# A change to a kernel

A Trainium2 kernel in Tile. Each change is traced through the code before it is run; then its result is given, and at the end why.

## The inputs

From the reference program:

~~~python
D_MODEL = 1024
BATCH = 1
SEQ = 256
DEPTH = 2
GRID_W = 64
CTX_LEN = 256
MLA_HEADS = 8
MLA_NOPE = 64
MLA_ROPE = 32
MLA_V = 64
MLA_QK = MLA_NOPE + MLA_ROPE
MLA_Q_LORA = 384
MLA_KV_LORA = 256
NA_HEADS = 8
NA_HEAD_DIM = 64
NA_WIDTH = NA_HEADS * NA_HEAD_DIM
NA_WIN_ROWS = 8
NA_WIN_COLS = 16
RW_HEADS = 8
RW_HEAD_DIM = 64
RW_WIDTH = RW_HEADS * RW_HEAD_DIM
RW_DECAY_LORA = 64
RW_ICLR_LORA = 64
RW_GATE_LORA = 128
RW_GN_EPS = 64e-5
RW_IN = 3 * RW_WIDTH + 2 * RW_DECAY_LORA + 2 * RW_ICLR_LORA + RW_GATE_LORA
N_BRANCHES = 3
IN_SIZES = (MLA_Q_LORA, MLA_KV_LORA, MLA_ROPE, NA_WIDTH, NA_WIDTH, NA_WIDTH, RW_IN, N_BRANCHES * D_MODEL)
IN_WIDTH = sum(IN_SIZES)
FFN_DENSE = 2816
N_EXPERTS = 8
TOP_K = 2
FFN_EXPERT = 3584
MOE_BLOCK = 128
N_DENSE = (DEPTH + 1) // 2
N_MOE = DEPTH // 2
Q_BLOCK = 128
ROPE_BASE = 10000.0
NORM_EPS = 1e-6
kernel_name = "hybrid_mla_natten_rwkv7_moe_dit_block"
~~~

The reference program's inputs, by name, type and shape:

~~~text
x: float32 [1, 256, 1024]
c: float32 [1, 1024]
ctx: float32 [1, 256, 1024]
c_ctx: float32 [1024]
mod_w: float32 [2, 1024, 6144]
mod_b: float32 [2, 6144]
norm1_g: float32 [2, 1024]
norm2_g: float32 [2, 1024]
w_in: float32 [2, 1024, 7200]
mla_cq_g: float32 [2, 384]
mla_wuq: float32 [2, 384, 768]
mla_ckv_g: float32 [2, 256]
mla_wukv: float32 [2, 256, 1024]
mla_qn_g: float32 [2, 96]
mla_kn_g: float32 [2, 96]
mla_wo: float32 [2, 512, 1024]
na_qn_g: float32 [2, 64]
na_kn_g: float32 [2, 64]
na_rpb: float32 [2, 8, 15, 31]
na_wo: float32 [2, 512, 1024]
rw_mu: float32 [2, 2, 1920]
rw_w0: float32 [2, 2, 512]
rw_w2: float32 [2, 2, 64, 512]
rw_a0: float32 [2, 2, 512]
rw_a2: float32 [2, 2, 64, 512]
rw_g2: float32 [2, 128, 512]
rw_kk: float32 [2, 512]
rw_ka: float32 [2, 512]
rw_rk: float32 [2, 8, 64]
rw_ln_g: float32 [2, 512]
rw_ln_b: float32 [2, 512]
rw_wo: float32 [2, 512, 1024]
w_out: float32 [2, 1024, 1024]
ffn_w1: float32 [1, 1024, 2816]
ffn_w3: float32 [1, 1024, 2816]
ffn_w2: float32 [1, 2816, 1024]
moe_router: float32 [1, 1024, 8]
moe_w1: float32 [1, 8, 1024, 3584]
moe_w3: float32 [1, 8, 1024, 3584]
moe_w2: float32 [1, 8, 3584, 1024]
~~~

## The kernel

This version passes the check below. Parts that the changes do not touch are left out, as marked.

~~~python
import math
from collections import deque
from itertools import chain, cycle
from contextlib import ExitStack, contextmanager
import numpy as np
import concourse.bass as bass
import concourse.tile as tile
from concourse import mybir
F32 = mybir.dt.float32
F32R = mybir.dt.float32r
I32 = mybir.dt.int32
AF = mybir.ActivationFunctionType
OP = mybir.AluOpType
AX = mybir.AxisListType
PSUM = bass.MemoryType.PSUM
D, KT, SEQ, CTX, T = 1024, 8, 256, 256, 512
# ... lines 17 to 45 left out
COLS = {}
# ... lines 47 to 55 left out
for _n, _s in (("id", 128), ("ones", 2), ("sel", 8), ("bd", 128), ("mam", 256), ("scanm", 512), ("tri", 128),
               ("iota", 128), ("lt8", 64), ("rope", 128), ("hs", 34), ("hst", 256), ("fold", 8)):
# ... lines 58 to 61 left out
def consts():
# ... lines 63 to 67 left out
    put("id", np.eye(128))
# ... lines 69 to 88 left out
    hs = np.zeros((128, 34))
    hs[p, 2 + p // 64] = 1.0
    put("hs", hs)
    put("hst", np.tile(np.concatenate([hs[:, 2:], hs[:, :32]]).T, (4, 1)))
# ... lines 93 to 101 left out
def prep(x, c, ctx, c_ctx, mod_w, mod_b, norm1_g, norm2_g, w_in,
# ... lines 103 to 116 left out
        one = np.ones(32, np.float32)
# ... lines 118 to 128 left out
    for l in range(2):
        w = w_in[l].reshape(KT, 128, -1)
        flat.append(np.concatenate([w[:, :, o:o + s].transpose(1, 0, 2).reshape(-1) for _, o, s in WIN]))
# ... lines 132 to 156 left out
class Kern:
    def __init__(s, ctx, tc, I, O, dbg=None):
        s.ctx, s.tc, s.nc, s.I, s.O, s.dbg = ctx, tc, tc.nc, I, O, dbg or {}
# ... lines 160 to 174 left out
        with s.tc.tile_pool(name=name, bufs=1) as sp, s.tc.tile_pool(name="ps" + name, bufs=1, space=PSUM) as pp:
# ... lines 176 to 180 left out
    def t(s, shape, tag, bufs, dt=F32, pool=None):
        s.n += 1
        return (pool or s.sp).tile(shape, dt, name=f"{tag}_{s.n}", tag=tag, bufs=bufs)
# ... lines 184 to 194 left out
    def ps(s, tag="mm"):
        s.n += 1
        pool, n = s.banks[tag]
        return pool.tile([128, 512], F32, name=f"p{tag}_{s.n}", tag="p" + tag, bufs=n)
# ... lines 199 to 201 left out
    def mark(s, label):
        if s.marks is not None:
            i = s.nc.cur_bb.bb.instructions
            s.marks.append((label, i[-1].name if len(i) else "I-0"))
    def c(s, n, w=None):
        o, k = CST[n]
        return s.cst[:, o:o + (w or k)]
    def col(s, l, n, i=0, k=1):
        o, _ = COLS[n]
        return s.cols[l][:, o + i:o + i + k]
    def setup(s, x):
# ... lines 213 to 227 left out
        s.id = s.c("id")
# ... lines 229 to 239 left out
    def split(s, src, k, w, cut=4, eng=None):
# ... lines 241 to 243 left out
        (eng or nc.sync).dma_start(raw, src)
        out = []
        for a in range(0, k, cut):
            b = min(cut, k - a)
            hi = s.wp.tile([128, b, w], F32R, name=f"whi{s.n}_{a}", tag="whi", bufs=3)
            lo = s.wp.tile([128, b, w], F32R, name=f"wlo{s.n}_{a}", tag="wlo", bufs=3)
            nc.scalar.activation(hi, raw[:, a:a + b], AF.Copy)
# ... lines 251 to 253 left out
    def pair(s, full, shape, tag, bufs=1, pool=None, out=None):
        nc = s.nc
        if out is None:
            out = s.t(shape, tag + "h", bufs, F32R, pool), s.t(shape, tag + "l", bufs, F32R, pool)
        hi, lo = out
        nc.scalar.activation(hi, full, AF.Copy)
        nc.vector.tensor_tensor(lo, full, hi.bitcast(F32), OP.subtract)
        return hi, lo
    def mm3(s, out, a, b, first, last):
# ... lines 263 to 265 left out
        nc.tensor.matmul(out, a[1], b[0], start=False, stop=last)
    def modulation(s, l, rounds):
# ... lines 268 to 271 left out
        for r in rounds:
# ... lines 273 to 291 left out
            nc.scalar.activation(row, acc, AF.Copy)
            tp = s.ps(tag="md")
            for q in range(4):
                nc.tensor.matmul(tp[:, 8 * q:8 * q + 8], row[:, 128 * q:128 * q + 128], s.c("sel"), start=(q == 0),
                                 stop=(q == 3), skip_group_check=True)
# ... lines 297 to 304 left out
    def square(s, xk):
# ... lines 306 to 311 left out
        if s.sq_n == KT:
            for tt in range(t0 // 128, 4):
                nc.tensor.matmul(s.sq_p[:, tt:tt + 1], s.sq_acc[:, 128 * tt:128 * tt + 128], s.c("ones", 1),
                                 start=tt == t0 // 128, stop=True, skip_group_check=True)
    def squares_end(s):
        a = s.sq_t0 // 128
        s.rs = s.t([128, 4], "rsx", 2, pool=s.cp)
        s.rstd(s.sq_p[:, a:4], s.rs[:, a:], D)
# ... lines 320 to 322 left out
    def norm_rows(s):
        t0 = s.sq_t0
        rb = s.ps()
        for tt in range(t0 // 128, 4):
            s.nc.tensor.matmul(rb[:, 128 * tt:128 * tt + 128], s.rs[:, tt:tt + 1].to_broadcast([128, 128]), s.id,
                               start=(tt == t0 // 128), stop=True, skip_group_check=True)
        return rb
    def norm_scale(s, l, gain, sc):
        A = s.t([128, 2, KT], "smallA", 2, pool=s.cp)
# ... lines 332 to 337 left out
    def norm(s, l, x, u, A, sh, t0=0):
        nc = s.nc
        rb = s.norm_rows()
        hi, lo = s.big("H", F32R), s.big("L", F32R)
        for k in range(KT):
# ... lines 343 to 351 left out
            else:
# ... lines 353 to 355 left out
                nc.scalar.activation(hi[:, k, t0:], v[:, t0:], AF.Copy)
                (nc.gpsimd if k < 6 else nc.vector).tensor_tensor(lo[:, k, t0:], v[:, t0:], hi[:, k, t0:].bitcast(F32), OP.subtract)
        return hi, lo
    def norm_first(s, x):
# ... lines 360 to 363 left out
        A = s.norm_scale(0, "n1", 1)
        hi, lo = s.big("H", F32R), s.big("L", F32R)
# ... lines 366 to 372 left out
    def norm_last(s, x, rb):
        nc = s.nc
        A = s.A
        F = s.big("H")
# ... lines 377 to 380 left out
    def serve(s, l, t0, extra):
# ... lines 382 to 390 left out
        def part(q):
            if q is None or len(q[2]) == KT:
# ... lines 393 to 396 left out
            nc.scalar.activation(hi, raw[:, k:k + 4], AF.Copy)
# ... lines 398 to 403 left out
        while q is not None:
            name, _, W = q
# ... lines 406 to 420 left out
        for _ in extra:
# ... lines 422 to 426 left out
    def shift(s, l, name, acc, t0):
# ... lines 428 to 430 left out
        nc.scalar.activation(z[:, t0:], acc[:, t0:], AF.Copy, scale=s.zc[l][:, i:i + 1])
# ... lines 432 to 449 left out
        k2 = s.cp.tile([128, 4], F32, name=f"kc2{l}")
        nc.vector.tensor_scalar(k2, s.col(l, "ka", 0, 4), 0.5, None, op0=OP.mult)
        k1 = s.cp.tile([128, 4], F32, name=f"kc1{l}")
        nc.vector.tensor_scalar(k1, k2, -1.0, 1.0, op0=OP.mult, op1=OP.add)
        s.kc1[l], s.kc2[l] = k1, k2
    def rw_common(s, l):
        nc = s.nc
        s.rw_derived(l)
        s.share()
        for tag, n in (("z", 6), ("kk", 2), ("lora", 1), ("kds", 1)):
# ... lines 460 to 468 stand in the diff
    def tmp(s, n=T):
        return s.t([128, n], "t2", 5)
    def rw_front(s, l, f, t0y):
        V, A, PE = s.nc.vector, s.nc.scalar, s.nc.tensor
        k = [s.need(f"k{2 * f + i}") for i in range(2)]
        kk = []
        st = s.ps(tag="rw")
        for i in range(2):
            q = s.t([128, T], "kk", 2)
            V.tensor_scalar(q, k[i], s.col(l, "kk", 2 * f + i), None, op0=OP.mult)
            sq = s.tmp()
            A.activation(sq, q, AF.Square)
            PE.matmul(st[32 * i:32 * i + 32], s.c("hs")[:, 2:], sq, start=True, stop=True)
# ... lines 482 to 488 left out
        for i in range(2):
            p = s.ps(tag="rw")
            PE.matmul(p, s.c("hst", 128)[32 * i:32 * i + 32], rt[32 * i:32 * i + 32], start=True, stop=True)
            V.tensor_tensor(kk[i], kk[i], p, OP.mult)
        v = [s.need(f"v{2 * f + i}") for i in range(2)]
        VN = s.piece(2, 1024 * f, 4, 256)
        for j in range(2):
            p = s.ps(tag="rw")
            for u in range(2):
                for i in range(2):
                    tt = 2 * j + u
                    PE.transpose(p[:, u * 256 + i * 128:u * 256 + i * 128 + 128], v[i][:, tt * 128:tt * 128 + 128], s.id)
            A.activation(VN[:, 2 * j:2 * j + 2, :].rearrange("p a b -> p (a b)"), p, AF.Copy)
            yield 0.5
        r = [s.need(f"r{2 * f + i}") for i in range(2)]
        s.F = k, kk, v, r, VN
    def rw_half(s, l, f, t0y):
        nc, V, A, PE, G = s.nc, s.nc.vector, s.nc.scalar, s.nc.tensor, s.nc.gpsimd
        c8 = lambda a: a.rearrange("p (c t) -> p c t", t=64)
        if not f:
            yield from s.rw_front(l, f, t0y)
        k, kk, v, r, VN = s.F
        KR, BK, bonus = {}, {}, []
        lora = s.t([128, 2, 256], "lora", 1)
        nc.sync.dma_start(lora, s.I["lora"][l, :, 0:2, 256 * f:256 * f + 256])
# ... lines 514 to 520 stand in the diff
            for d in range(2):
                KR[d, i] = kr = KRt[:, 2 * i + d]
                BK[d, i] = bk = BKt[:, 2 * i + d]
                acc = s.ps(tag="rw")
                PE.matmul(acc, lora[64 * d:64 * d + 64, 0, i * 128:i * 128 + 128], s.wd[64 * d:64 * d + 64, :], start=True,
                          stop=True)
                lw = s.tmp()
                A.activation(lw, acc, AF.Tanh, bias=s.h0[l][:, 4 * d + hp:4 * d + hp + 1], scale=0.5)
                acc2 = s.ps(tag="rw")
                PE.matmul(acc2, lora[64 * d:64 * d + 64, 1, i * 128:i * 128 + 128], s.ad[64 * d:64 * d + 64, :], start=True,
                          stop=True)
                ta = s.tmp()
                A.activation(ta, acc2, AF.Tanh, bias=s.h0[l][:, 8 + 4 * d + hp:9 + 4 * d + hp], scale=0.5)
                V.tensor_scalar(lw, lw, -0.5 * DEC, -0.5 * DEC, op0=OP.mult, op1=OP.add)
                cum = s.tmp()
                V.tensor_tensor_scan(cum, s.c("scanm"), lw, 0.0, OP.mult, OP.add)
                if d:
                    V.tensor_tensor(lw, lw, cum, OP.subtract)
                    V.tensor_tensor(c8(lw), c8(lw), c8(cum)[:, :, 63:64].to_broadcast([128, 8, 64]), OP.add)
                    cum = lw
                P, iP = s.tmp(), s.tmp()
                A.activation(P, cum, AF.Exp)
# ... lines 543 to 549 stand in the diff
                    V.tensor_tensor(kr[:, :, 0, 1:64], q8[:, :, 1:64], P8[:, :, 0:63], OP.mult)
                e = 63 - e
                V.tensor_copy(kr[:, :, 0, e:e + 1], q8[:, :, e:e + 1])
                c0 = t0y // 64
# ... lines 554 to 564 stand in the diff
                    kd0 = kd
                yield s.W["prep"]
            u = s.tmp()
            V.scalar_tensor_tensor(u[:, t0y:], kd0[:, t0y:], s.col(l, "rk", hp), r[i][:, t0y:], op0=OP.mult, op1=OP.mult)
            pb = s.ps(tag="rw")
            PE.matmul(pb[:, t0y:], s.c("bd"), u[:, t0y:], start=True, stop=True)
            bn = s.t([128, T], "bonus", 2)
            V.tensor_tensor(bn[:, t0y:], pb[:, t0y:], v[i][:, t0y:], OP.mult)
            bonus.append(bn)
        if not f:
            s.todo[:0] = ["k2", "k3", "v2", "v3", "r2", "r3"]
        AB = s.piece(1, 0, 32, 64)
        for q in range(4):
            i, hh = divmod(q, 2)
            p = s.ps(tag="rw")
# ... lines 580 to 588 stand in the diff
        for g in range(4):
            b = g % 2
            sl = slice(32 * g, 32 * g + 32)
            V.transpose(X[sl].rearrange("p r c -> p c r"), AB[sl, :, 32 * b:32 * b + 32].rearrange("p i c -> p c i"))
        V.memset(X.rearrange("p r c -> p (r c)")[:, 0:1024:33], 1.0)
        pr = s.piece(2, 2048, 1024)
        for t in range(2, 32):
            w = pr[:, 0:t * t].rearrange("p (j q) -> p j q", j=t)
            V.tensor_tensor(w, X[:, t:t + 1, 0:t].to_broadcast([128, t, t]), X[:, 0:t, 0:t].rearrange("p q j -> p j q"), OP.mult)
            V.tensor_reduce(X[:, t, 0:t], w, AX.X, OP.add)
            yield s.W["inv"] * (0.4 + t * t / 480.0)
        TT = s.piece(1, 2048, 32, 64)
        s.nc.gpsimd.memset(TT[32:64, :, 0:32], 0.0)
        s.nc.gpsimd.memset(TT[64:96, :, 32:64], 0.0)
        NT = s.piece(2, 1024 * (3 if f else 1), 32, 32)
        for g in range(4):
            d, b = divmod(g, 2)
            sl = slice(32 * g, 32 * g + 32)
            view = (X[sl], X[sl].rearrange("p r c -> p c r"))
            V.transpose(TT[sl, :, 32 * b:32 * b + 32].rearrange("p i c -> p c i"), view[d])
            if b == d:
                V.transpose(NT[sl].rearrange("p i c -> p c i"), view[1 - d])
        W = s.piece(2, 2048, 32, 32)
        for j in range(2):
            p = s.ps(tag="rw")
            for q in range(16):
                i = 16 * j + q
                o = slice(32 * q, 32 * q + 32)
                PE.matmul(p[0:32, o], AB[32:64, i, 0:32], TT[32:64, i, 32:64], start=(q == 0), stop=(q == 15), skip_group_check=True)
                PE.matmul(p[64:96, o], AB[96:128, i, 0:32], NT[96:128, i, :], start=(q == 0), stop=(q == 15), skip_group_check=True)
            A.activation(W[0:32, 16 * j:16 * j + 16, :].rearrange("p a b -> p (a b)"), p[0:32], AF.Copy)
            V.tensor_copy(W[64:96, 16 * j:16 * j + 16, :].rearrange("p a b -> p (a b)"), p[64:96])
            p = s.ps(tag="rw")
            for q in range(16):
                i = 16 * j + q
                o = slice(32 * q, 32 * q + 32)
                PE.matmul(p[0:32, o], NT[0:32, i, :], W[0:32, i, :], start=(q == 0), stop=(q == 15), skip_group_check=True)
                PE.matmul(p[96:128, o], W[64:96, i, :], TT[64:96, i, 0:32], start=(q == 0), stop=(q == 15), skip_group_check=True)
            yield s.W["merge"]
            A.activation(TT[0:32, 16 * j:16 * j + 16, 32:64], p[0:32].rearrange("p (a b) -> p a b", b=32), AF.Copy)
            V.tensor_copy(TT[96:128, 16 * j:16 * j + 16, 0:32], p[96:128].rearrange("p (a b) -> p a b", b=32))
        Y = s.piece(2, 1024 * old, 4, 256)
        HO = [slice(0, 64), slice(64, 128)]
        chunk = lambda n: (n, 3 - n if n < 4 else 11 - n)
        width = lambda n: 128 if 64 * n >= t0y else 64
        def inner(n, st):
            ch, wd = chunk(n), width(n)
            p = [s.ps(tag="rw") for _ in range(2)]
            for i in range(2):
                for d in range(2):
                    o = (2 * i + d) * wd
                    for hh in range(2):
                        PE.matmul(p[hh][:, o:o + wd], BK[d, i][HO[hh], ch[d]].rearrange("p a b -> p (a b)"),
                                  KR[d, i][HO[hh], ch[d]].rearrange("p a b -> p (a b)")[:, :wd], start=(o == 0), stop=(o == 3 * wd),
                                  skip_group_check=True)
            for hh in range(2):
                st["am", hh] = p[hh]
        def mask(n, hh, st):
            wd = width(n)
            am = s.t([128, 2, 2, 128], "am", 4)
# ... lines 649 to 668 stand in the diff
            for i in range(2):
                for d in range(2):
                    o = (2 * i + d) * 128
# ... lines 672 to 760 stand in the diff
                w = next(front, None)
                if w:
                    yield w * s.W["front"]
        for w in front:
            yield w * s.W["front"]
        s.R = dict(Y=Y, bonus=bonus)
    def rw_out(s, l, f, R, t0):
        nc, V, A, PE = s.nc, s.nc.vector, s.nc.scalar, s.nc.tensor
        a = t0 // 128
        n = 4 - a
        y = R["Y"].rearrange("p a (h v) -> p (a h) v", h=4)[:, 4 * a:]
        g = 4 * n
        st = s.t([128, 3, 16], "gst", 2)
        V.tensor_reduce(st[:, 0, :g], y, AX.X, OP.add)
        V.tensor_scalar(st[:, 0, :g], st[:, 0, :g], 1.0 / 64, None, op0=OP.mult)
        V.tensor_tensor(y, y, st[:, 0, :g].unsqueeze(2).to_broadcast([128, g, 64]), OP.subtract)
# ... lines 777 to 781 left out
        V.tensor_tensor(y, y, st[:, 2, :g].unsqueeze(2).to_broadcast([128, g, 64]), OP.mult)
        for i in range(2):
            hp = 2 * f + i
            p = s.ps(tag="rw")
            for tt in range(a, 4):
                PE.transpose(p[:, 128 * tt:128 * tt + 128], R["Y"][:, tt, 128 * i:128 * i + 128], s.id)
            yt = s.tmp()
            V.tensor_scalar(yt[:, t0:], p[:, t0:], s.col(l, "lng", hp), s.col(l, "lnb", hp), op0=OP.mult, op1=OP.add)
            V.tensor_tensor(yt[:, t0:], yt[:, t0:], R["bonus"][i][:, t0:], OP.add)
            pg = s.ps(tag="rw")
# ... lines 792 to 801 left out
    def spill(s, l, name, acc, w, t0, func=AF.Copy, scale=1.0):
        st = s.t([128, T], "stage", 2, pool=s.so)
        s.nc.scalar.activation(st[:w, t0:], acc[:w, t0:], func, scale=scale)
        s.store(l, name, st, w, t0, s.nc.scalar)
    def store(s, l, name, st, w=128, t0=0, eng=None):
# ... lines 807 to 813 left out
    def token_rstd(s, p, col, sqs, n, t0, out):
        nc = s.nc
        first = True
        for i, sq in enumerate(sqs):
            for tt in range(t0 // 128, 4):
                nc.tensor.matmul(p[:, col + tt:col + tt + 1], sq[:, 128 * tt:128 * tt + 128], s.c("ones", 1), start=first,
                                 stop=True, skip_group_check=True)
# ... lines 821 to 823 left out
    def latent(s, l, name, k, t0):
        nc = s.nc
        P, sqs = [], []
        for i in range(k):
# ... lines 828 to 835 left out
            pr = (s.t([128, T], "yh", 5, F32R), s.t([128, T], "yl", 5, F32R))
            P.append(s.pair(c[:, t0:], None, None, out=(pr[0][:, t0:], pr[1][:, t0:])) and pr)
        rs = s.t([128, 4], "rs4", 2)
        s.token_rstd(s.ps(tag="tp"), 0, sqs, 128 * k, t0, rs)
        return P, rs
    def head96(s, l, N, tt0, which, O):
        nc, V, A, PE = s.nc, s.nc.vector, s.nc.scalar, s.nc.tensor
        rope = s.c("rope").rearrange("p (a c d) -> p a c d", a=2, c=2)
        g = s.qs[l][:96, 0:1] if which == 0 else s.col(l, "kn")[:96, :]
        st = s.t([128, 4, 8], "st8", 2)
# ... lines 846 to 851 left out
        for tt in range(tt0, 4):
            X = N[:, tt]
            V.tensor_tensor(X, X, st[:, tt].unsqueeze(2).to_broadcast([128, 8, 96]), OP.mult)
            tl = X[:, :, 64:96]
            V.tensor_tensor(tl, tl, s.ropeg[:, 32 * which:32 * which + 32].unsqueeze(1).to_broadcast([128, 8, 32]), OP.mult)
            if tt >= 2:
# ... lines 858 to 860 left out
                for f in range(2):
                    for x in range(2):
                        V.tensor_tensor(u[:, :, x, f, :], t4[:, :, x, 1 - f, :],
                                        rope[:, a, 1, 16 * x + 8 * f:16 * x + 8 * f + 8].unsqueeze(1).to_broadcast([128, 8, 8]),
                                        OP.mult)
                V.tensor_tensor(tl, tl, rope[:, a, 0, :].unsqueeze(1).to_broadcast([128, 8, 32]), OP.mult)
                V.tensor_tensor(tl, tl, u.rearrange("p h x f d -> p h (x f d)"), OP.add)
            for j in range(2):
                p = s.ps(tag="tp")
                for h in range(4):
                    PE.transpose(p[:96, 128 * h:128 * h + 128], X[:, 4 * j + h, :], s.id)
                dst = O[:96, 4 * j:4 * j + 4, 128 * tt:128 * tt + 128]
                src = p[:96].rearrange("p (h t) -> p h t", h=4)
                if j:
                    V.tensor_scalar(dst, src, g, None, op0=OP.mult)
                else:
                    A.activation(dst, src, AF.Copy, scale=g)
            yield s.W["h96"]
    def mla_keys(s, l):
        nc, V, A, PE = s.nc, s.nc.vector, s.nc.scalar, s.nc.tensor
# ... lines 881 to 886 left out
        for tt in range(4):
            PE.transpose(p[:, 32 * tt:32 * tt + 32], kr[:32, 128 * tt:128 * tt + 128], s.id[:32, :32])
        for tt in range(4):
            V.tensor_copy(kN[:, tt, :, 64:96], p[:, 32 * tt:32 * tt + 32].unsqueeze(1).to_broadcast([128, 8, 32]))
        for j in range(2):
            W = s.split(s.I["wukv"][l, j], 2, 512, cut=1)
            for tt in range(4):
# ... lines 894 to 898 left out
                A.activation(kN[:, tt, 4 * j:4 * j + 4, 0:64], a4[:, :, 0, :], AF.Copy, scale=rk[:, tt:tt + 1])
# ... lines 900 to 905 left out
    def mla_queries(s, l, t0):
        A = s.nc.scalar
# ... lines 908 to 910 left out
        for j in range(3):
            W = s.split(s.I["wuq"][l, j], 3, 256, cut=2)
            for tt in range(t0 // 128, 4):
# ... lines 914 to 917 left out
                A.activation(qN[:, tt].rearrange("p h d -> p (h d)")[:, 256 * j:256 * j + 256], acc[:, :256], AF.Copy,
                             scale=rq[:, tt:tt + 1])
            yield s.W["mlag"]
        qT = s.big("H")
# ... lines 922 to 927 left out
        V = s.nc.vector
# ... lines 929 to 947 left out
    def na_prep(s, l, t0):
        nc, V, A, PE = s.nc, s.nc.vector, s.nc.scalar, s.nc.tensor
        out = {}
        st = s.ps(tag="tp")
        both = (("nk", 0, s.col(l, "nak")), ("nq", t0, s.qs[l][:, 1:2]))
        for u, (name, a, g) in enumerate(both):
# ... lines 954 to 959 left out
            for i in range(4):
                PE.matmul(st[32 * i:32 * i + 32, a:], s.c("hs")[:, 2 * u:2 * u + 32], sq[i][:, a:], start=(u == 0), stop=True,
                          skip_group_check=True)
        rt = s.t([128, T], "sq", 2)
        A.activation(rt, st, AF.Sqrt, bias=s.bias[EPS], scale=1.0 / 64)
# ... lines 965 to 967 left out
        for u, (name, a, g) in enumerate(both):
            for i in range(4):
                p = s.ps(tag="tp")
                PE.matmul(p[:, a:], s.c("hst")[32 * i:32 * i + 32, 128 - 128 * u:256 - 128 * u], rt[32 * i:32 * i + 32, a:],
# ... lines 972 to 976 left out
        for tt in range(4):
            p = s.ps(tag="tp")
            for i in range(4):
                PE.transpose(p[:, 128 * i:128 * i + 128], vt[i][:, 128 * tt:128 * tt + 128], s.id)
            A.activation(vN[:, tt, :], p, AF.Copy)
# ... lines 982 to 985 left out
    def attend(s, l, br, q, k, vN, t0, bias, ahead=2):
        nc, V, A, PE = s.nc, s.nc.vector, s.nc.scalar, s.nc.tensor
        units = [(2 * p + hh, u) for p in range(4) for u in ([] if t0 else [-1]) + [0, 1] for hh in range(2)]
        st = {}
        def scores(h, u):
            S = s.ps(tag="sc")
            m = s.t([128, 3, 2], "am", 6)
            E = next(s.Es)
            if u < 0:
                for qt in range(2):
                    PE.matmul(S[:, 256 * qt:256 * qt + 256], q(h, 128 * qt, 128 * qt + 128), k(h, 0, 256), start=(qt == 0),
                              stop=True, skip_group_check=True)
# ... lines 998 to 1003 left out
                V.tensor_tensor(E2, E2, m[:, 2, :].unsqueeze(2).to_broadcast([128, 2, 256]), OP.mult)
            else:
                PE.matmul(S, q(h, 256 + 128 * u, 384 + 128 * u), k(h, 0, 512), start=True, stop=True)
                if bias is not None:
# ... lines 1008 to 1014 left out
        def turn(h, u):
            E = st.pop((h, u))
            p = s.ps(tag="tp")
            for kt in range(2 if u < 0 else 4):
                for qt in range(2 if u < 0 else 1):
                    o = (256 * kt + 128 * qt) if u < 0 else 128 * kt
                    i = (256 * qt + 128 * kt) if u < 0 else 128 * kt
                    PE.transpose(p[:, o:o + 128], E[:, i:i + 128], s.id)
            st[h, u, "T"] = PT = next(s.PTs)
            A.activation(PT, p, AF.Copy)
        def values(h, u):
            pr, hh = divmod(h, 2)
            if not hh:
                return
            first = u == (0 if t0 else -1)
            if first:
                st["py"] = s.ps(tag="py")
            py = st["py"]
            PT = [st.pop((h - 1 + b, u, "T")) for b in range(2)]
            n, w, o = (2, 256, 0) if u < 0 else (4, 128, 256 + 128 * u)
            for kt in range(n):
                for b in range(2):
                    PE.matmul(py[64 * b:64 * b + 64, o:o + w], vN[:, kt, 64 * (h - 1 + b):64 * (h + b)], PT[b][:, w * kt:w * kt + w],
                              start=(first and kt == 0), stop=(kt == n - 1), skip_group_check=True)
            if u > 0:
                y = s.t([128, T], "stage", 2, pool=s.so)
                A.activation(y[:, t0:], py[:, t0:], AF.Copy)
                if br == "a" and pr > 1:
                    s.ya[pr] = y
                else:
                    s.store(l, f"y{br}{pr}", y, t0=t0, eng=A)
        n = len(units)
        for i in range(n + ahead + 1):
            if i < n:
                scores(*units[i])
            if i > ahead:
                values(*units[i - ahead - 1])
# ... lines 1052 to 1054 left out
    def merge(s, l, t0, branches):
        V = s.nc.vector
        for br in branches:
            b = "abr".index(br)
            Y = []
            for i in range(4):
                y = s.ya.pop(i) if br == "a" and i > 1 else s.load(l, f"y{br}{i}", "t2", 4, t0)
                pr = (s.t([128, T], "yh", 5, F32R), s.t([128, T], "yl", 5, F32R))
                s.pair(y[:, t0:], None, None, out=(pr[0][:, t0:], pr[1][:, t0:]))
                Y.append(pr)
            for j in range(4):
                W = s.split(s.I["wo"][l, b, j], 4, 256, cut=2)
                for m in range(2):
                    acc = s.ps()
                    for k in range(4):
                        w = (W[k][0][:, 128 * m:128 * m + 128], W[k][1][:, 128 * m:128 * m + 128])
                        s.mm3(acc[:, t0:], w, (Y[k][0][:, t0:], Y[k][1][:, t0:]), k == 0, k == 3)
# ... lines 1072 to 1074 left out
                    if s.mg is None:
# ... lines 1076 to 1083 left out
    def project(s, l, t0):
        nc, V = s.nc, s.nc.vector
        hi, lo = s.big("H", F32R), s.big("X", F32R)
# ... lines 1087 to 1091 left out
        src = s.I["xT"] if l == 0 else s.xd
        for m in range(8):
            nc.sync.dma_start(x[:, m, t0:], src[:, m, t0:])
        s.squares_begin(t0, "tp", ("t2", 4))
        s.lp = s.ps(tag="py")
        for m in range(8):
            W = s.split(s.I["wout"][l, m], KT, 128)
# ... lines 1099 to 1111 left out
    def router_begin(s):
        nc, PE = s.nc, s.nc.tensor
        s.A = s.norm_scale(1, "n2", 4)
        s.rtw = s.t([128, KT, 32], "rtw", 1)
        nc.gpsimd.memset(s.rtw, 0.0)
        nc.vector.tensor_tensor(s.rtw[:, :, :NE], s.router, s.A[:, 0].unsqueeze(2).to_broadcast([128, KT, NE]), OP.mult)
        p = s.ps(tag="tp")
        for k in range(KT):
            PE.matmul(p[:, 0:NE], s.mods[1][:, 0, 24 + k:25 + k].to_broadcast([128, 128]), s.router[:, k], start=(k == 0),
# ... lines 1121 to 1125 left out
    def router_end(s):
        nc = s.nc
        parts = s.t([128, 256], "rtw", 1)
        nc.scalar.activation(parts, s.lp[:, 0:256], AF.Copy)
        p = s.ps(tag="tp")
        for tt in range(2):
            nc.tensor.matmul(p[:, 8 * tt:8 * tt + 8], parts[:, 128 * tt:128 * tt + 128], s.c("fold"), start=(tt == 0), stop=(tt == 1),
                             skip_group_check=True)
        s.lg = s.cp.tile([128, 2, NE], F32, name="lg")
        for tt in range(2):
            nc.vector.scalar_tensor_tensor(s.lg[:, tt], p[:, 8 * tt:8 * tt + 8], s.rs[:, 2 + tt:3 + tt], s.lshift, op0=OP.mult,
# ... lines 1137 to 1142 left out
    def ffn(s, x, first):
        nc, V, A = s.nc, s.nc.vector, s.nc.scalar
        H = []
        s.share()
        for f in range(FT):
            acc = []
            for u in range(2):
                W = s.split(s.I["ffn"][u, f], KT, 128) if f or u else first
# ... lines 1151 to 1160 left out
            H.append(s.pair(g, [128, T], "hid", FT - 12, out=out))
        s.squares_begin(0, "st")
        for m in range(8):
            acc = s.ps()
            for k0 in range(0, FT, 8):
                n = min(8, FT - k0)
                W = s.split(s.I["ffn2"][m, :, k0:k0 + n, :], n, 128)
                for k in range(n):
                    s.mm3(acc, W[k], H[k0 + k], k0 + k == 0, k0 + k == FT - 1)
# ... lines 1170 to 1173 left out
    def route(s):
        nc, V, A, PE = s.nc, s.nc.vector, s.nc.scalar, s.nc.tensor
        lg = s.lg
        mask = [s.t([128, 2, 8], "rmask", 3) for _ in range(2)]
        rank = s.t([128, 2, 8], "rmask", 3)
        c, d = [s.t([128, 2, 8, 8], "mg", 2) for _ in range(2)]
        li = lg.unsqueeze(2).to_broadcast([128, 2, 8, 8])
        lj = lg.unsqueeze(3).to_broadcast([128, 2, 8, 8])
# ... lines 1182 to 1184 left out
        V.tensor_tensor(d2, d2, s.c("lt8").unsqueeze(1).to_broadcast([128, 2, 64]), OP.mult)
# ... lines 1186 to 1189 left out
        s.both = both = s.t([128, 2, 8], "both", 1)
# ... lines 1191 to 1194 left out
        PE.matmul(p[:, 16:32], s.c("ones", 1).to_broadcast([128, 128]), b16, start=False, stop=True, skip_group_check=True)
# ... lines 1196 to 1210 left out
        V.tensor_tensor(gw, mask[0], top[:, 2, :].unsqueeze(2).to_broadcast([128, 2, 8]), OP.mult)
        V.tensor_tensor(t, mask[1], top[:, 3, :].unsqueeze(2).to_broadcast([128, 2, 8]), OP.mult)
        V.tensor_tensor(gw, gw, t, OP.add)
    def dispatch(s, pos, both, n, OH):
        V = s.nc.vector
# ... lines 1216 to 1218 left out
    def combine(s, gw, n, OH, OHT, ws):
        for e in range(n):
            p = s.ps()
            for tt in range(2):
                s.nc.tensor.transpose(p[:, 128 * tt:128 * tt + 128], OH[:, tt, e, :].bitcast(F32), s.id)
            s.nc.scalar.activation(OHT[:, e, :], p[:, 0:256], AF.Copy)
        pw = s.ps()
        for e in range(n):
            for tt in range(2):
                s.nc.tensor.matmul(pw[:, e:e + 1], OH[:, tt, e, :].bitcast(F32), gw[:, tt, e:e + 1], start=(e == 0 and tt == 0),
                                   stop=(tt == 1), skip_group_check=True)
        s.nc.vector.tensor_copy(ws, pw[:, 0:n])
    def gather(s, hN, OH, e, n, xb):
        PE = s.nc.tensor
        w = 128 * n
        for k in range(KT):
            p = s.ps()
            for u in range(2):
                for tt in range(2):
                    PE.matmul(p[:, w * u:w * u + w], hN[u][:, tt, 128 * k:128 * k + 128],
                              OH[:, tt, e:e + n, :].rearrange("p e t -> p (e t)"), start=(u == 0 and tt == 0), stop=(tt == 1),
                              skip_group_check=True)
            src = p[:, :2 * w].rearrange("p (u t) -> p u t", u=2)
# ... lines 1242 to 1245 left out
    def experts(s, jobs, x, gt):
        nc, V, A, PE = s.nc, s.nc.vector, s.nc.scalar, s.nc.tensor
        def turn(g):
            p = s.ps(tag="rw")
# ... lines 1250 to 1252 left out
        def second(job, j, hT, middle=None, pool=()):
            W = s.mtake(pool)
            if j == 0:
                job["py"] = [s.ps(tag="at") for _ in range(2)]
            py = job["py"]
# ... lines 1258 to 1268 left out
                        p = s.ps(tag="rw")
# ... lines 1270 to 1276 left out
        for job in jobs:
            for j in range(7):
                end = j == 6 and job is jobs[-1]
                xb, o = job["x"]()
                ph = []
                for u in range(2):
                    W = s.mtake(() if prev or u else (0, 2, 4, 6))
# ... lines 1284 to 1299 left out
    def blocks(s, jobs):
        prev = None
        for w13, w2 in jobs:
            for j in range(7):
                end = j == 6 and w2 is jobs[-1][1]
# ... lines 1305 to 1315 left out
    def fetch(s, n=None, extra=None):
        while s.nextw is not None and len(s.raws) < (n or s.slots):
# ... lines 1318 to 1327 left out
            src = s.nextw
            if len(src.shape) == 4:
                src = src.rearrange("o p k w -> (o p) k w")
# ... lines 1331 to 1349 left out
        nc, V, A, PE = s.nc, s.nc.vector, s.nc.scalar, s.nc.tensor
# ... lines 1351 to 1353 left out
                p = s.ps(tag="rw")
# ... lines 1355 to 1377 left out
        nc, tc, V = s.nc, s.tc, s.nc.vector
# ... lines 1379 to 1425 left out
def body(tc, I, O, dbg=None, marks=None):
# ... lines 1427 to 1517 left out
def kernel(**inputs):
# ... lines 1519 to 1522 left out
    I = {k: nc.dram_tensor("in_" + k, v.shape, mybir.dt.from_np(v.dtype), kind="ExternalInput").ap() for k, v in g.items()}
    O = {"out": nc.dram_tensor("out_0", (128, KT, SEQ), F32, kind="ExternalOutput").ap()}
# ... lines 1525 to 1529 left out
~~~

## The check

Each version is built for the chip and then run in the instruction-level simulator with its race detector on. The run must end, and the outputs must be finite and agree with the reference within bounds. A version can fail by a data race, a semaphore race, a deadlock, NaN or inf, wrong values, a read of memory that it has not written, or a refusal by the build. The simulator fills memory that was never written with NaN and refuses most reads of bytes that still belong to an earlier tile. Tile gives a tile its slot at its first write; tiles of one tag take their slots in the order in which the code first writes them, while other ready work may be reordered; a deadlock over slots is found when the kernel is built.

## Change 1, to the kernel above

~~~diff
--- before.py
+++ after.py
@@ -460,9 +460,6 @@
             s.t([128, T], tag, n)
         s.g2 = s.t([128, 512], "g2", 1)
         nc.sync.dma_start(s.g2, s.I["lora"][l, :, 2])
-        s.Hs = [s.t([128, 2, 2, 128], "hst", 2) for _ in range(2)]
-        for h in s.Hs:
-            s.nc.gpsimd.memset(h, 0.0)
         s.wd = s.need("wd")
         nc.scalar.activation(s.wd, s.wd, AF.Tanh)
         s.ad = s.need("ad")
@@ -514,7 +511,7 @@
         KRt = s.big("X").rearrange("p (u i) (e c t) -> p u (i e) c t", u=4, i=2, e=4, c=2)
         BKt = s.piece(0, 0, 32, 2, 64).rearrange("p (u c) e t -> p u c e t", u=4)
         old = 3 * (1 - f)
-        PC = s.t([128, 2, 2, 8], "pc", 1)
+        PC = s.t([128, 8, 2, 2, 2], "pc", 1)
         for i in range(2):
             hp = 2 * f + i
             kd0 = None
@@ -543,7 +540,8 @@
                 A.activation(iP, cum, AF.Exp, scale=-1.0)
                 P8, q8 = c8(P), c8(kk[i])
                 e = 0 if d else 63
-                V.tensor_copy(PC[:, i, d, :].unsqueeze(2), P8[:, :, e:e + 1])
+                V.tensor_tensor(PC[:, :, d, i], P8[:, :, e:e + 1].to_broadcast([128, 8, 2]),
+                                s.c("hs")[:, 2:4].unsqueeze(1).to_broadcast([128, 8, 2]), OP.mult)
                 if d:
                     V.tensor_tensor(kr[:, :, 0, 0:63], q8[:, :, 0:63], P8[:, :, 1:64], OP.mult)
                 else:
@@ -554,11 +552,14 @@
                 V.tensor_tensor(kr[:, c0:, 1, :], c8(r[i])[:, c0:], P8[:, c0:], OP.mult)
                 u = s.tmp()
                 V.scalar_tensor_tensor(u, kk[i], -0.5, iP, op0=OP.mult, op1=OP.mult)
-                V.scalar_tensor_tensor(bk[:, :, d, :], c8(ta), 1.0, c8(u), op0=OP.add, op1=OP.mult)
+                V.scalar_tensor_tensor(bk.rearrange("p (c x) e t -> p c (x e t)", x=2)[:, :, 64:192],
+                                       ta.rearrange("p (c x) -> p c x", c=4), 1.0, u.rearrange("p (c x) -> p c x", c=4),
+                                       op0=OP.add, op1=OP.mult)
                 kd = s.t([128, T], "kds", 1) if not d else s.tmp()
                 V.tensor_scalar(kd, ta, s.kc2[l][:, hp:hp + 1], s.kc1[l][:, hp:hp + 1], op0=OP.mult, op1=OP.add)
                 V.tensor_tensor(kd, kd, k[i], OP.mult)
-                V.tensor_tensor(bk[:, :, 1 - d, :], c8(kd), c8(iP), OP.mult)
+                c42 = lambda a: a.rearrange("p (c x t) -> p c x t", c=4, x=2)
+                V.tensor_tensor(bk.rearrange("p (c x) e t -> p c (x e) t", x=2)[:, :, 0:4:3, :], c42(kd), c42(iP), OP.mult)
                 if d:
                     V.tensor_tensor(kd0[:, t0y:], kd0[:, t0y:], kd[:, t0y:], OP.add)
                 else:
@@ -580,9 +581,9 @@
             R = slice(64 * hh, 64 * hh + 64)
             for ch in range(8):
                 o = slice(64 * ch, 64 * ch + 64)
-                PE.matmul(p[0:64, o], KR[0, i][R, ch, 0, :], BK[0, i][R, ch, 0, :], start=(ch == 0), stop=(ch == 7),
+                PE.matmul(p[0:64, o], KR[0, i][R, ch, 0, :], BK[0, i][R, ch, 1 - ch % 2, :], start=(ch == 0), stop=(ch == 7),
                           skip_group_check=True)
-                PE.matmul(p[64:128, o], BK[1, i][R, ch, 1, :], KR[1, i][R, ch, 0, :], start=(ch == 0), stop=(ch == 7),
+                PE.matmul(p[64:128, o], BK[1, i][R, ch, 1 - ch % 2, :], KR[1, i][R, ch, 0, :], start=(ch == 0), stop=(ch == 7),
                           skip_group_check=True)
             V.tensor_tensor(AB[:, 8 * q:8 * q + 8, :], c8(p), s.mam[:, 1, 0:64].unsqueeze(1).to_broadcast([128, 8, 64]), OP.mult)
         X = s.piece(2, 1024 * old, 32, 32)
@@ -649,20 +650,15 @@
             V.tensor_tensor(am[:, :, :, :wd], st["am", hh][:, :4 * wd].rearrange("p (i d t) -> p i d t", i=2, d=2),
                             s.mam[:, :, :wd].unsqueeze(1).to_broadcast([128, 2, 2, wd]), OP.mult)
             st["am", hh] = am
-        def values(n, st):
-            ch = chunk(n)
-            st["uv"] = UV = [s.t([128, 4, 64], "uv", 4) for _ in range(2)]
-            for d in range(2):
-                A.activation(UV[d][HO[1 - d]].rearrange("p a b -> p (a b)"), VN[HO[ch[d] % 2], ch[d] // 2, :], AF.Copy)
+        kp = lambda n, d: HO[chunk(n)[d] % 2]
+        bp = lambda n, d: HO[1 - chunk(n)[d] % 2]
+        val = lambda n, d, q: VN[kp(n, d), chunk(n)[d] // 2, 64 * q:64 * q + 64]
+        heads = [(i, hh, d, 2 * i + hh) for i in range(2) for hh in range(2) for d in range(2)]
         def right(n, st):
-            pr = s.ps(tag="rw")
-            for q in range(4):
-                i, hh = divmod(q, 2)
-                for d in range(2):
-                    PE.matmul(pr[HO[d], 64 * q:64 * q + 64], st["am", hh][HO[1 - d], i, d, 0:64], st["uv"][d][HO[1 - d], q, :],
-                              start=(q == 0), stop=(q == 3), skip_group_check=True)
-            st["rs"] = Rs = s.t([128, 256], "rs", 2)
-            A.activation(Rs, pr[:, 0:256], AF.Copy)
+            st["pr"] = pr = s.ps(tag="rw")
+            for i, hh, d, q in heads:
+                PE.matmul(pr[HO[d], 64 * q:64 * q + 64], st["am", hh][kp(n, d), i, d, 0:64], val(n, d, q), start=(q == 0),
+                          stop=(n == 0 and q == 3), skip_group_check=True)
         def keys(n, st):
             ch = chunk(n)
             pb = s.ps(tag="rw")
@@ -672,89 +668,89 @@
                     PE.transpose(pb[:, o:o + 128], BK[d, i][:, ch[d]].rearrange("p a b -> p (a b)"), s.id)
             st["bn"] = BN = s.t([128, 2, 2, 128], "bn", 2)
             A.activation(BN.rearrange("p a b c -> p (a b c)"), pb, AF.Copy)
+        def begin(n, H, st, out):
+            ch, last = chunk(n), n == 7
+            st["ph"] = ph = [s.ps(tag="rw") for _ in range(2)]
+            if H is not None:
+                for d in range(2):
+                    for hh in range(2):
+                        PE.matmul(ph[d][HO[hh], 0:128], s.id[:, HO[hh]], H[:, :, d, HO[hh]], start=True, stop=False,
+                                  skip_group_check=True)
+                if out:
+                    for d in range(2):
+                        for i in range(2):
+                            PE.matmul(ph[d][kp(n, d), 128 + 128 * i:256 + 128 * i], KR[d, i][:, ch[d], 1, :], H[:, i, d, :],
+                                      start=False, stop=False, skip_group_check=True)
+            for i, hh, d, q in heads:
+                PE.matmul(ph[d][HO[hh], 64 * i:64 * i + 64], st["bn"][kp(n, d), i, d, HO[hh]], val(n, d, q),
+                          start=(H is None and i == 0), stop=False, skip_group_check=True)
+            if out:
+                for i, hh, d, q in heads:
+                    PE.matmul(ph[d][kp(n, d), 128 + 64 * q:192 + 64 * q], st["am", hh][kp(n, d), i, d, 64:128], val(n, d, q),
+                              start=False, stop=False, skip_group_check=True)
+        def end(n, U, st, out):
+            ch, ph = chunk(n), st["ph"]
+            Hn = s.t([128, 2, 2, 128], "hst", 2)
+            for d in range(2):
+                for i in range(2):
+                    for hh in range(2):
+                        PE.matmul(ph[d][HO[hh], 64 * i:64 * i + 64], st["bn"][bp(n, d), i, d, HO[hh]], U[bp(n, d), 2 * i + hh, :],
+                                  start=False, stop=(i == 1), skip_group_check=True)
+                if n < 7:
+                    V.tensor_tensor(Hn[:, :, d, :].rearrange("p i (h v) -> p i h v", h=2),
+                                    ph[d][:, 0:128].rearrange("p (i v) -> p i v", i=2).unsqueeze(2).to_broadcast([128, 2, 2, 64]),
+                                    PC[:, ch[d], d].unsqueeze(3).to_broadcast([128, 2, 2, 64]), OP.mult)
+            return Hn
+        def outputs(n, U, st):
+            ch, ph = chunk(n), st["ph"]
+            for d in range(2):
+                for i in range(2):
+                    for hh in range(2):
+                        q = 2 * i + hh
+                        PE.matmul(ph[d][kp(n, d), 128 + 64 * q:192 + 64 * q], st["am", hh][bp(n, d), i, d, 64:128],
+                                  U[bp(n, d), q, :], start=False, stop=(q == 3), skip_group_check=True)
+                dst, src = Y[kp(n, d), ch[d] // 2, :], ph[d][kp(n, d), 128:384]
+                if n % 4 < 2:
+                    A.activation(dst, src, AF.Copy)
+                else:
+                    V.tensor_tensor(dst, dst, src, OP.add)
         st = {}
-        values(0, st)
         inner(0, st)
         for hh in range(2):
             mask(0, hh, st)
+        keys(0, st)
         right(0, st)
-        keys(0, st)
-        H = Hd = None
+        H = None
         front = s.rw_front(l, 1, t0y) if not f else iter(())
         for n in range(8):
             ch, nx = chunk(n), {}
-            UV, Rs = st["uv"], st["rs"]
-            last = n == 7
+            last, out = n == 7, 64 * n >= t0y
             if H is not None:
-                pr = s.ps(tag="rw")
                 for i in range(2):
                     for d in range(2):
-                        PE.matmul(pr[HO[d], 128 * i:128 * i + 128], KR[d, i][:, ch[d], 0, :], H[:, i, d, :], start=(i == 0),
+                        PE.matmul(st["pr"][HO[d], 128 * i:128 * i + 128], KR[d, i][:, ch[d], 0, :], H[:, i, d, :], start=False,
                                   stop=(i == 1), skip_group_check=True)
-                V.tensor_tensor(Rs, pr[:, 0:256], Rs, OP.add)
+            Rs = s.t([128, 256], "rs", 2)
+            A.activation(Rs, st["pr"][:, 0:256], AF.Copy)
+            begin(n, H, st, out)
+            yield s.W["chain"]
+            pu = s.ps(tag="rw")
+            for i, hh, d, q in heads:
+                PE.matmul(pu[bp(n, d), 64 * q:64 * q + 64], TT[HO[d], 8 * q + ch[d], :], Rs[HO[d], 64 * q:64 * q + 64],
+                          start=(q == 0), stop=(q == 3), skip_group_check=True)
+            U = s.t([128, 4, 64], "uv", 2)
+            V.tensor_copy(U.rearrange("p a b -> p (a b)"), pu[:, 0:256])
             if not last:
                 inner(n + 1, nx)
             yield s.W["chain"]
-            pu = s.ps(tag="rw")
-            for q in range(4):
-                for d in range(2):
-                    PE.matmul(pu[HO[d], 64 * q:64 * q + 64], TT[HO[d], 8 * q + ch[d], :], Rs[HO[d], 64 * q:64 * q + 64],
-                              start=(q == 0), stop=(q == 3), skip_group_check=True)
+            Hn = end(n, U, st, out)
+            if out:
+                outputs(n, U, st)
             if not last:
                 mask(n + 1, 0, nx)
-            V.tensor_copy(UV[0][0:64].rearrange("p a b -> p (a b)"), pu[0:64, 0:256])
-            A.activation(UV[1][64:128].rearrange("p a b -> p (a b)"), pu[64:128, 0:256], AF.Copy)
-            yield s.W["chain"]
-            if not last:
-                Hn = s.Hs[n % 2]
-                ph = s.ps(tag="rw")
-                for i in range(2):
-                    for d in range(2):
-                        for hh in range(2):
-                            o = (2 * i + d) * 64
-                            PE.matmul(ph[HO[hh], o:o + 64], st["bn"][:, i, d, HO[hh]], UV[d][:, 2 * i + hh, :], start=(o == 0),
-                                      stop=(o == 192), skip_group_check=True)
                 mask(n + 1, 1, nx)
-                for d in range(2):
-                    for i in range(2):
-                        for hh in range(2):
-                            o = (2 * i + d) * 64
-                            g = PC[HO[hh], i, d, ch[d]:ch[d] + 1]
-                            dst = Hn[HO[hh], i, d, HO[hh]]
-                            if H is None:
-                                V.tensor_scalar(dst, ph[HO[hh], o:o + 64], g, None, op0=OP.mult)
-                            else:
-                                V.scalar_tensor_tensor(dst, ph[HO[hh], o:o + 64], g, Hd[HO[hh], i, d, HO[hh]], op0=OP.mult,
-                                                       op1=OP.add)
-                if n < 6:
-                    Hd = s.t([128, 2, 2, 128], "hd", 2)
-                    nch = chunk(n + 1)
-                    for d in range(2):
-                        G.tensor_tensor(Hd[:, :, d, :], Hn[:, :, d, :], PC[:, :, d, nch[d]:nch[d] + 1].to_broadcast([128, 2, 128]),
-                                        OP.mult)
-                values(n + 1, nx)
-                if n < 6:
-                    keys(n + 1, nx)
+                keys(n + 1, nx)
                 right(n + 1, nx)
-            if 64 * n >= t0y:
-                py = s.ps(tag="rw")
-                for d in range(2):
-                    rows = HO[ch[d] % 2]
-                    for i in range(2):
-                        if H is not None:
-                            PE.matmul(py[rows, 128 * i:128 * i + 128], KR[d, i][:, ch[d], 1, :], H[:, i, d, :], start=(i == 0),
-                                      stop=False, skip_group_check=True)
-                    for q in range(4):
-                        PE.matmul(py[rows, 64 * q:64 * q + 64], st["am", q % 2][:, q // 2, d, 64:128], UV[d][:, q, :],
-                                  start=(H is None and q == 0), stop=(q == 3), skip_group_check=True)
-                for d in range(2):
-                    rows = HO[ch[d] % 2]
-                    dst = Y[rows, ch[d] // 2, :]
-                    if n % 4 < 2:
-                        A.activation(dst, py[rows, 0:256], AF.Copy)
-                    else:
-                        V.tensor_tensor(dst, dst, py[rows, 0:256], OP.add)
-            if not last:
                 H, st = Hn, nx
             yield s.W["chain"]
             if n > 2:
~~~

### Trace

1. The hunks, in order.
- Hunk 1 drops `s.Hs` (tag "hst", 2 slots) and its two GpSimd memsets.
- Hunks 2 and 3: `PC` becomes [128, 8, 2, 2, 2], written as `PC[:, :, d, i]` = P8 column × `hs[:, 2:4]`.
- Hunk 4: the halves of `bk` are placed by chunk parity, not by `d`.
- Hunk 5: the AB matmuls index `1 - ch % 2`.
- Hunk 6: `values` goes; `right` reads `VN` directly and keeps `pr` open in PSUM.
- Hunk 7: new `begin`, `end`, `outputs`; banks `ph[0]`, `ph[1]`, `pu` of tag "rw"; `U` (tag "uv", 2), `Hn` (tag "hst", 2); "hd" goes.

2. Layout of `bk`. Per chunk pair, `(x e t)` spans 256 columns: x0e0, x0e1, x1e0, x1e1. `64:192` is x0e1 and x1e0, filled from `ta`, `u` in rows of 128. So b sits at e=1 for even chunks and e=0 for odd: e = 1 - ch%2, the index of hunk 5. `0:4:3` picks x0e0 and x1e1, so k sits at e = ch%2. All four slots are written.

3. `kp` and `bp`. `inner` and `keys` turn (e, t) into partitions, so k rows lie at `HO[ch % 2]` = `kp`, b rows at `bp`. `VN` holds chunk ch at partitions 64·(ch%2), also `kp`; both matmul operands start on the same partition. With `chunk(n)`: n=0 (0,3), n=1 (1,2), n=4 (4,7), n=7 (7,4). The parities always differ, so `kp(n,0)` and `kp(n,1)` are opposite halves. The mask `s.mam[:, :, :wd]` formerly met rows ordered by `d`; now by parity. The `mam` constant is left out, so whether its two halves are equal cannot be settled; wrong values are possible here.

4. `PC` and `Hn`. `hs[p, 2 + p // 64] = 1` makes `PC[p, ch, d, i, h]` zero for the other head. `Hn[:, :, d, :]` is written whole: ph[p, i, v] × PC, block diagonal, all 128 columns, both `d`. This replaces the removed memsets. At n=7 `Hn` is never written, and `H, st = Hn, nx` is under `if not last`, so it is never read. One PSUM input, one SBUF input: legal for VectorE.

5. State algebra. Old: Hn = ph·g + H·g. New: the identity matmul puts `H[:, :, d, HO[hh]]` rows `HO[hh]` into `ph[d][HO[hh], 0:128]`, the k and b terms add, then × g. Equal.

6. Written-bits of `ph[d]`. For n ≥ 1, `start=True` for hh=0 and hh=1 clears the bank over partitions 0–63 and 64–127; columns 128:384 are then overwritten by the first `start=False` matmul and added to by the rest. For n=0, `start` falls on i=0 for both hh, before any other write to those partitions; the `out` matmuls find clear bits. This follows the Trainium skill, page "PSUM — Partial Sum Buffer", on `first_mm` clearing bank × quadrants. Values hold.

7. Slots of "rw". In trip n: `pr(n)` is freed by the `Rs` copy; `ph[0]`, `ph[1]` live to the `Hn` products and `outputs`; `pu` to the `U` copy; `inner(n+1)` takes two more, freed by `mask`. Peak: ph×2, p×2, with `pu` possibly fifth. The readers of `ph` need only `U` and PE work; `end` is traced after `inner`. The count `s.banks["rw"]` is left out, so a slot deadlock is neither shown nor excluded. "am" (4): two of trip n, two of n+1. "bn" (2), "uv" (2), "hst" (2) suffice.

8. Row tiles in one bank. The same skill page warns that different row tiles may not write one bank at the same time without software synchronisation, and that this raises the collision error on one bank × quadrant; different quadrants of a bank ran clean for engine pairs. The Trainium skill, page "TensorE: Matmul & The Clock Gate", states that K<128 matmuls in distinct row groups run concurrently. Tile orders two TensorE instructions by queue only. Each bank is traced by (row group, output partitions).

9. `pr` in `right(n)`. d=0 uses rows `kp(n,0)`, output 0–63; d=1 the other rows, output 64–127. Different row tiles, different quadrants, the shape the old `right` had with rows `HO[1 - d]`. The later K=128 `KR × H` matmuls span all rows and overlap both row groups, and wait on VectorE's `Hn`. `pu`: rows `HO[d]`, output `bp(n,d)`, one row tile per quadrant pair. No quadrant sees two disjoint row tiles.

10. `ph[d]` at n=0, `H is None`. `begin(0)` writes `ph[0]` from rows `kp` = 0–63 into partitions 0–127. `end(0)` writes the same bytes, `ph[0][HO[hh], 64*i:64*i+64]`, from rows `bp` = 64–127. Two disjoint row tiles, same bank, same quadrants: new in this change, since the old `ph` matmul used `st["bn"][:, i, d, HO[hh]]` with K=128. Is there an order?

11. The chain. `end` reads `U`, so it waits on `V.tensor_copy(U, pu)`, which waits on the `pu` matmuls. In traced order `begin` precedes `pu`. The TensorE page states that matmuls start and end in program order, so completion of the last `pu` matmul implies `begin` is complete, if `begin` is queued before `pu`. Tile may reorder ready work. `begin(0)` needs `bn` (written by `keys(0)` before `right(0)`), `am`, `VN` and a slot. `pu` needs `Rs`, which needs `right` and a ScalarE copy. `ph[0]`, `ph[1]` and `pu` share tag "rw", so their first writes keep code order: `ph` first. The remaining `begin` matmuls have their inputs ready earlier than `pu` and are traced earlier, so they go ahead of it. The `U` wait then separates the row tiles.

12. Middle trip, n=5, ch (5,6), `out` true. `begin`: identity and `KR` matmuls with K=128, then rows `kp`; d=0 rows 64–127 into `ph[0]`, d=1 rows 0–63 into `ph[1]`: separate banks, one row tile each. `end` and `outputs`: rows `bp` only per bank, after `U`. VectorE reads `ph[d][:, 0:128]` between `end` and `outputs` writes of columns 128:384; Tile serialises same-bank pairs of two engines. n=7: no `Hn` read; `Y` gets copy for n%4<2, add otherwise; chunk 4 is copied at n=4 (d=0), added at n=7 (d=1).

13. `U`. `pu[:, 0:256]` is written on both halves, `start=(q == 0)` once per `d`, so the full copy reads written bytes, and `U[bp(n, d)]` holds direction d. `Rs` reads `pr` after both groups. At width 64, `am[..., 64:128]` is read only under `out`, the same test as `width`.

14. Weighing. No fault is certain from the printed lines. Possible ones, by order met: a slot deadlock on "rw" (count unseen), a bank conflict between the `kp` and `bp` row tiles in `ph[d]`, wrong values from `mam` halves (unseen). The riskiest new access is the `end` matmul from `st["bn"][bp(n, d), ...]` into `ph[d]`; it is closed by `V.tensor_copy(U..., pu[:, 0:256])`, resting on `begin` being queued before `pu`. The version is expected to pass, with modest margin.

Verdict before the run: it passes the check (chance of passing: 57 in 100).

### Result

The version passed the check. It also gave the right result on a Trainium2 chip.

## Why change 1 passed

A near version failed with a data race:

~~~text
PsumBankConflict: PSUM bank conflict (core 0): PE WRITE(prw_283_1670) and the earlier PE WRITE(prw_283_1670) both use PSUM bank 3, partitions 0-31, and nothing orders them: the earlier instruction is PE instruction #888 and engine PE is only synchronized with PE instructions through #871. PSUM collision: two Tensor Engine matmuls from different row tiles (stationary operands at SBUF partitions 0 and 64, tiling mode 64x64) write the same PSUM bank quadrant (partitions 0-63 and 0-63) without ordering. The PE array runs different row tiles of one tiling mode concurrently; on trn2 this is NRT error 1004 (PSUM_COLLISION) at 4 or more fp32 columns per matmul and silently wrong sums at 1-2 columns. [cut]
~~~

From that version to this one (the hunks that bear on the fault; 2 others are left out):

~~~diff
--- before.py
+++ after.py
@@ -663,9 +660,4 @@
                 PE.matmul(pr[HO[d], 64 * q:64 * q + 64], st["am", hh][kp(n, d), i, d, 0:64], val(n, d, q), start=(q == 0),
                           stop=(n == 0 and q == 3), skip_group_check=True)
-        def state_right(n, H, st):
-            ch = chunk(n)
-            for i, hh, d, q in heads:
-                PE.matmul(st["pr"][HO[d], 64 * q:64 * q + 64], KR[d, i][HO[hh], ch[d], 0, :], H[HO[hh], i, d, :], start=False,
-                          stop=(q == 3), skip_group_check=True)
         def keys(n, st):
             ch = chunk(n)
@@ -677,49 +669,56 @@
             st["bn"] = BN = s.t([128, 2, 2, 128], "bn", 2)
             A.activation(BN.rearrange("p a b c -> p (a b c)"), pb, AF.Copy)
-        def state_begin(n, H, st):
-            st["ph"] = ph = s.ps(tag="rw")
+        def begin(n, H, st, out):
+            ch, last = chunk(n), n == 7
+            st["ph"] = ph = [s.ps(tag="rw") for _ in range(2)]
             if H is not None:
-                PE.matmul(ph[:, 0:256], s.id, H.rearrange("p a b c -> p (a b c)"), start=True, stop=False, skip_group_check=True)
+                for d in range(2):
+                    for hh in range(2):
+                        PE.matmul(ph[d][HO[hh], 0:128], s.id[:, HO[hh]], H[:, :, d, HO[hh]], start=True, stop=False,
+                                  skip_group_check=True)
+                if out:
+                    for d in range(2):
+                        for i in range(2):
+                            PE.matmul(ph[d][kp(n, d), 128 + 128 * i:256 + 128 * i], KR[d, i][:, ch[d], 1, :], H[:, i, d, :],
+                                      start=False, stop=False, skip_group_check=True)
             for i, hh, d, q in heads:
-                o = (2 * i + d) * 64
-                PE.matmul(ph[HO[hh], o:o + 64], st["bn"][kp(n, d), i, d, HO[hh]], val(n, d, q), start=(H is None and o == 0),
-                          stop=False, skip_group_check=True)
-        def state_end(n, U, st):
-            ph = st["ph"]
-            for i, hh, d, q in heads:
-                o = (2 * i + d) * 64
-                PE.matmul(ph[HO[hh], o:o + 64], st["bn"][bp(n, d), i, d, HO[hh]], U[bp(n, d), q, :], start=False, stop=(o == 192),
-                          skip_group_check=True)
-            H = s.t([128, 2, 2, 64], "hst", 2)
-            V.tensor_tensor(H.rearrange("p a b c -> p (a b) c"), ph[:, 0:256].rearrange("p (a c) -> p a c", a=4),
-                            PC[:, n].rearrange("p a b -> p (a b)").unsqueeze(2).to_broadcast([128, 4, 64]), OP.mult)
-            return H
-        def out_begin(n, H, st):
-            ch = chunk(n)
-            st["py"] = py = s.ps(tag="rw")
-            for i, hh, d, q in heads:
-                PE.matmul(py[kp(n, d), 64 * q:64 * q + 64], st["am", hh][kp(n, d), i, d, 64:128], val(n, d, q), start=(q == 0),
-                          stop=False, skip_group_check=True)
-            if H is not None:
+                PE.matmul(ph[d][HO[hh], 64 * i:64 * i + 64], st["bn"][kp(n, d), i, d, HO[hh]], val(n, d, q),
+                          start=(H is None and i == 0), stop=False, skip_group_check=True)
+            if out:
                 for i, hh, d, q in heads:
-                    PE.matmul(py[kp(n, d), 64 * q:64 * q + 64], KR[d, i][HO[hh], ch[d], 1, :], H[HO[hh], i, d, :], start=False,
-                              stop=False, skip_group_check=True)
-        def out_end(n, U, st):
-            ch, py = chunk(n), st["py"]
-            for i, hh, d, q in heads:
-                PE.matmul(py[kp(n, d), 64 * q:64 * q + 64], st["am", hh][bp(n, d), i, d, 64:128], U[bp(n, d), q, :], start=False,
-                          stop=(q == 3), skip_group_check=True)
+                    PE.matmul(ph[d][kp(n, d), 128 + 64 * q:192 + 64 * q], st["am", hh][kp(n, d), i, d, 64:128], val(n, d, q),
+                              start=False, stop=False, skip_group_check=True)
+        def end(n, U, st, out):
+            ch, ph = chunk(n), st["ph"]
+            Hn = s.t([128, 2, 2, 128], "hst", 2)
             for d in range(2):
-                dst = Y[kp(n, d), ch[d] // 2, :]
+                for i in range(2):
+                    for hh in range(2):
+                        PE.matmul(ph[d][HO[hh], 64 * i:64 * i + 64], st["bn"][bp(n, d), i, d, HO[hh]], U[bp(n, d), 2 * i + hh, :],
+                                  start=False, stop=(i == 1), skip_group_check=True)
+                if n < 7:
+                    V.tensor_tensor(Hn[:, :, d, :].rearrange("p i (h v) -> p i h v", h=2),
+                                    ph[d][:, 0:128].rearrange("p (i v) -> p i v", i=2).unsqueeze(2).to_broadcast([128, 2, 2, 64]),
+                                    PC[:, ch[d], d].unsqueeze(3).to_broadcast([128, 2, 2, 64]), OP.mult)
+            return Hn
+        def outputs(n, U, st):
+            ch, ph = chunk(n), st["ph"]
+            for d in range(2):
+                for i in range(2):
+                    for hh in range(2):
+                        q = 2 * i + hh
+                        PE.matmul(ph[d][kp(n, d), 128 + 64 * q:192 + 64 * q], st["am", hh][bp(n, d), i, d, 64:128],
+                                  U[bp(n, d), q, :], start=False, stop=(q == 3), skip_group_check=True)
+                dst, src = Y[kp(n, d), ch[d] // 2, :], ph[d][kp(n, d), 128:384]
                 if n % 4 < 2:
-                    A.activation(dst, py[kp(n, d), 0:256], AF.Copy)
+                    A.activation(dst, src, AF.Copy)
                 else:
-                    V.tensor_tensor(dst, dst, py[kp(n, d), 0:256], OP.add)
+                    V.tensor_tensor(dst, dst, src, OP.add)
         st = {}
         inner(0, st)
         for hh in range(2):
             mask(0, hh, st)
+        keys(0, st)
         right(0, st)
-        keys(0, st)
         H = None
         front = s.rw_front(l, 1, t0y) if not f else iter(())
@@ -728,9 +727,11 @@
             last, out = n == 7, 64 * n >= t0y
             if H is not None:
-                state_right(n, H, st)
+                for i in range(2):
+                    for d in range(2):
+                        PE.matmul(st["pr"][HO[d], 128 * i:128 * i + 128], KR[d, i][:, ch[d], 0, :], H[:, i, d, :], start=False,
+                                  stop=(i == 1), skip_group_check=True)
             Rs = s.t([128, 256], "rs", 2)
             A.activation(Rs, st["pr"][:, 0:256], AF.Copy)
-            if not last:
-                inner(n + 1, nx)
+            begin(n, H, st, out)
             yield s.W["chain"]
             pu = s.ps(tag="rw")
@@ -741,16 +742,13 @@
             V.tensor_copy(U.rearrange("p a b -> p (a b)"), pu[:, 0:256])
             if not last:
-                state_begin(n, H, st)
+                inner(n + 1, nx)
+            yield s.W["chain"]
+            Hn = end(n, U, st, out)
+            if out:
+                outputs(n, U, st)
+            if not last:
                 mask(n + 1, 0, nx)
-            yield s.W["chain"]
-            if not last:
-                Hn = state_end(n, U, st)
                 mask(n + 1, 1, nx)
-                if n < 6:
-                    keys(n + 1, nx)
-            if out:
-                out_begin(n, H, st)
-                out_end(n, U, st)
-            if not last:
+                keys(n + 1, nx)
                 right(n + 1, nx)
                 H, st = Hn, nx
~~~

The weak place is the K=64 matmuls that replace the old K=128 ones. The PSUM skill page says different row tiles may not write one bank at once without software synchronisation; that page's measurement and the message both put the error on one bank quadrant.

The near version had one `ph` bank. In `state_begin`, `heads` runs `d` innermost, so `st["bn"][kp(n, d), i, d, HO[hh]]` alternates between SBUF partitions 0 and 64 while both write `ph[HO[hh], o:o + 64]`. At n=0 the chunks are (0,3): rows 0–63, then rows 64–127, both into partitions 0–63. That fits "partitions 0 and 64 ... partitions 0-63 and 0-63" and is likely the reported pair; the message names the tile only as `prw_283_1670` and the earlier write only as #888, so it does not single out the line. `state_right` has the same shape with rows `HO[hh]` into `pr[HO[d]]`.

`st["ph"] = ph = [s.ps(tag="rw") for _ in range(2)]` gives each direction its bank, so the K=64 matmuls of `begin` use only `kp(n, d)` rows in each bank. The `bp` rows in `end` and `outputs` read `U`, which waits through `V.tensor_copy(U..., pu[:, 0:256])` on later TensorE work. The state terms return to K=128 over the block-diagonal `H[:, i, d, :]`, which the `hs`-masked `PC` builds.

The trace in hindsight. Steps 10 to 12 decided it: one K=64 row tile per `ph[d]` bank in `begin`, and the `U` copy between the `kp` and `bp` rows. Two unordered row tiles in one bank quadrant, which both points rule out, is the hazard the near version hit. Step 3 rested on the left-out `mam` constant and step 7 on the left-out count in `s.banks["rw"]`; the pass and the correct chip result settle both: the values agree and the build found no slot deadlock. Step 11 inferred that `begin` is queued before `pu`; the race detector raised nothing for this schedule. Step 9 gave no wait for `right(n + 1)` followed by the K=128 writes beyond `Hn`, and that held.

To carry over. When a change splits a K=128 matmul into K=64 ones at SBUF partitions 0 and 64, list (row tile, bank, output quadrant) for each and check that two row tiles of one tiling mode never share a bank quadrant unless a wait or an explicit drain lies between them. An innermost loop that flips the row half while writing the same partitions of one PSUM tile is the pattern to look for; `right` flips it too, but into different quadrants.
